# A change to a kernel

A Trainium2 kernel in Tile. Each change is traced through the code before it is run; then its result is given, and at the end why.

## The inputs

From the reference program:

~~~python
D_MODEL = 1024
BATCH = 1
SEQ = 512
DEPTH = 2
F_WIDTH = D_MODEL
F_GROUP_DIM = 128
F_GROUPS = F_WIDTH // F_GROUP_DIM
RET_HEADS = 4
RET_DK = D_MODEL // RET_HEADS
RET_DV = D_MODEL // RET_HEADS
RET_QK = RET_HEADS * RET_DK
RET_V = RET_HEADS * RET_DV
CHUNK = 128
ROPE_BASE = 10000.0
DECAY_OFFSET_FWD = 0.0
DECAY_OFFSET_BWD = 0.5
D_FF = 2816
CONV_WIDTH = 3
N_MOD = 6
EPS = 1e-6
IN_SIZES = (F_WIDTH, RET_QK, RET_QK, RET_V, RET_V, D_MODEL, D_MODEL)
D_IN = F_WIDTH + 2 * RET_QK + 2 * RET_V + 2 * D_MODEL
DEPTH_2 = 1
CTX_LEN = 256
GRID_W = 64
N_MOD_2 = 9
M_HEADS = 4
M_HD = 128
M_W = M_HEADS * M_HD
CONV_W = 3
POOL_WINDOWS = (2, 4, 8, 16)
POOL_GROUPS = len(POOL_WINDOWS)
POOL_W = 512
POOL_GW = POOL_W // POOL_GROUPS
MIX_W = M_W + POOL_W
M_COLS = 3 * M_W + 4 * M_HEADS
IN_COLS = M_COLS + POOL_W
_drawn_inputs = setup_inputs
def setup_inputs(seed=0):
    out = dict(first_inputs(seed))
    for name, value in second_inputs(seed + 1).items():
        if name != "x":
            out[name + "_2"] = value
    return out
def setup_inputs(seed=0):
    import zlib
    import numpy as np
    out = dict(_drawn_inputs(seed))
    spreads = {}
    factors = {'norm1_g': 6.387,
     'norm2_g': 5.009,
     'conv_b': 5.343,
     'conv_b_2': 3.691,
     'i_bias_2': 8.0,
     'head_norm_2': 4.978}
    for name, (base, spread) in spreads.items():
        noise = np.random.default_rng([zlib.crc32(name.encode()), seed]).standard_normal(out[name].shape)
        drawn = base * np.exp(spread * noise) if base else spread * noise
        out[name] = __import__('jax').numpy.asarray(drawn.astype(out[name].dtype))
    for name, factor in factors.items():
        out[name] = (out[name] * factor).astype(out[name].dtype)
    return out
~~~

## The kernel

This version passes the check below. Parts that the changes do not touch are left out, as marked.

~~~python
import math
from contextlib import ExitStack
import numpy as np
import concourse.bass as bass
import concourse.tile as tile
from concourse import mybir
from concourse._compat import with_exitstack
from concourse.masks import make_identity
F32 = mybir.dt.float32
F32R = mybir.dt.float32r
BF16 = mybir.dt.bfloat16
I32 = mybir.dt.int32
AF = mybir.ActivationFunctionType
ALU = mybir.AluOpType
PSUM = bass.MemoryType.PSUM
P = 128
D = 1024
KD = D // P
S = 512
DEPTH = 2
DFF = 2816
NPAIR = DFF // P
HEADS = 4
CTX = 256
T2 = CTX + S
EPS = 1e-6
# ... lines 27 to 29 left out
HALVES = [(0, 256), (256, 512)]
RGUESS = 1596981248.0
RA, RB, RC, RD = -3.957985960161154, 4.58417016965793, -0.8428823065236795, 1.486394837158597
LEAD = 0.3741598747514828
WMAX = 1056
COLS = [
# ... lines 36 to 40 left out
COFF = {}
# ... lines 42 to 45 left out
NCOLS = _o
@with_exitstack
def tile_two_blocks(ctx: ExitStack, tc: tile.TileContext, I, out):
    nc = tc.nc
    pe, act, dve, pool_e, sp = nc.tensor, nc.scalar, nc.vector, nc.gpsimd, nc.sync
    cst = ctx.enter_context(tc.tile_pool(name="cst", bufs=1))
    xp = ctx.enter_context(tc.tile_pool(name="xp", bufs=1))
    wp = ctx.enter_context(tc.tile_pool(name="wp", bufs=4))
    hp = ctx.enter_context(tc.tile_pool(name="hp", bufs=8))
    tp = ctx.enter_context(tc.tile_pool(name="tp", bufs=6))
    crs = ExitStack()
    crp = crs.enter_context(tc.tile_pool(name="crp", bufs=1, side="right"))
    pp = ctx.enter_context(tc.tile_pool(name="pp", bufs=6, space=PSUM))
    sp_ = ctx.enter_context(tc.tile_pool(name="spp", bufs=2, space=PSUM))
    dp = ctx.enter_context(tc.tile_pool(name="dp", bufs=1, space=bass.MemoryType.DRAM))
    uid = [0]
    def nm(s):
        uid[0] += 1
        return f"{s}_{uid[0]}"
    def T(n=S, tag="t", pool=None, dt=F32, p=P, bufs=None):
        t = (pool or tp).tile([p, n], dt, tag=tag, name=nm(tag), bufs=bufs)
        return t
    def PS(n=S, tag="mm"):
        pool = pp if tag == "mm" else sp_
        return pool.tile([P, 512], F32, tag=tag, name=nm(tag))[:, :n]
    def f(ap):
        return ap.bitcast(F32)
    ident = cst.tile([P, P], F32, name="ident")
    make_identity(nc, ident)
    identL = cst.tile([P, P], F32, name="identL")
    dve.tensor_scalar(identL, ident, LEAD, None, op0=ALU.mult)
    meanc = cst.tile([P, 3], F32, name="meanc")
# ... lines 78 to 80 left out
    zero = cst.tile([1, P], BF16, name="zero")
    dve.memset(zero, 0.0)
    def col(name, i):
        o = COFF[name] + i
        return cols[:, o:o + 1]
    bgq = []
    bgr = [0.0, 0.0]
    def wload(src, n, p=P, eng=None, per=1):
        raw = wp.tile([P, WMAX], F32, tag="raw", name=nm("raw"), bufs=4)
        sp.dma_start(raw[:p, :n] if per == 1 else raw[:p, :n].rearrange("p (m c) -> p m c", m=per), src)
        w = wsplit(raw[:p, :n], n, p, eng)
        bgr[0] += bgr[1]
        while bgr[0] >= 1.0:
            bgr[0] -= 1.0
            if bgq:
                bgq.pop(0)()
        return w
    def wsplit(raw, n, p=P, eng=None):
        hi = wp.tile([P, WMAX], F32R, tag="whi", name=nm("whi"))
        lo = wp.tile([P, WMAX], F32R, tag="wlo", name=nm("wlo"))
        act.activation(hi[:p, :n], raw, AF.Copy)
        (eng or dve).tensor_tensor(lo[:p, :n], raw, f(hi[:p, :n]), op=ALU.subtract)
        return hi[:p, :n], lo[:p, :n]
    def whold(src, n, slots):
        raw = wp.tile([P, WMAX], F32, tag="raw", name=nm("raw"), bufs=4)
        sp.dma_start(raw[:, :n], src)
        hi, lo = slots()
        act.activation(hi, raw[:, :n], AF.Copy)
        dve.tensor_tensor(lo, raw[:, :n], f(hi), op=ALU.subtract)
        return hi, lo
    def wk(w, k, width=P):
        return w[0][:, k * width:(k + 1) * width], w[1][:, k * width:(k + 1) * width]
    def split(src, hi, lo, eng=None):
        act.activation(hi, src, AF.Copy)
        (eng or dve).tensor_tensor(lo, src, f(hi), op=ALU.subtract)
    def mm(outs, ws, first=True, last=True, more=False):
        if more:
            first = False
        n = len(ws)
        for k, (wh, wl) in enumerate(ws):
            for ps, r in outs:
                pe.matmul(ps, lhsT=wh, rhs=r[k][0], start=first and k == 0, stop=False, skip_group_check=more)
                pe.matmul(ps, lhsT=wh, rhs=r[k][1], start=False, stop=False, skip_group_check=more)
            for ps, r in outs:
                pe.matmul(ps, lhsT=wl, rhs=r[k][0], start=False, stop=last and k == n - 1,
                          skip_group_check=more)
    def rsqrt_small(m, n, tag="sy"):
# ... lines 128 to 144 left out
    def mean_sq(parts, n):
        nt = n // P
        pm = PS(nt, "sm")
        pe.matmul(pm, lhsT=zero, rhs=zero[:, 0:nt], start=True, stop=False)
        for i, (sq, mc) in enumerate(parts):
            for t in range(nt):
                pe.matmul(pm[:, t:t + 1], lhsT=sq[:, t * P:(t + 1) * P], rhs=meanc[:, mc:mc + 1],
                          start=False, stop=i == len(parts) - 1 and t == nt - 1)
        return pm
    def bcast(y, n):
        pr = PS(n, "sm")
        for t in range(n // P):
            pe.matmul(pr[:, t * P:(t + 1) * P], lhsT=y[:, t:t + 1].to_broadcast([P, P]), rhs=identL,
                      start=True, stop=True)
        return pr
    def rstd_bcast(parts, n):
        return bcast(rsqrt_small(mean_sq(parts, n), n // P), n)
    def sumsq(tiles, n, scale=None, tail=2, na=1):
        both = T() if scale else T(S, "acc", bufs=1)
        parts = [both[:, i * n:(i + 1) * n] for i in range(na)]
        for k, t in enumerate(tiles):
# ... lines 166 to 181 left out
    def cut(tiles, c):
        return [t[:, c[0]:c[1]] for t in tiles]
    def hslots(n, tags=("hh", "hl"), pool=None):
        return [((pool or hp).tile([P, n], F32R, tag=tags[0], name=nm(tags[0]), bufs=8),
                 (pool or hp).tile([P, n], F32R, tag=tags[1], name=nm(tags[1]), bufs=8)) for _ in range(KD)]
    def scale_shift(tiles, R, G, SH, h, c):
        n = c[1] - c[0]
        for k, t in enumerate(tiles):
            hi, lo = h[k][0][:, c[0]:c[1]], h[k][1][:, c[0]:c[1]]
            tt = T()[:, :n]
            dve.scalar_tensor_tensor(tt, t, G(k), R, op0=ALU.mult, op1=ALU.mult)
            act.activation(hi, tt, AF.Identity, bias=SH(k))
            dve.scalar_tensor_tensor(lo, tt, SH(k), f(hi), op0=ALU.add, op1=ALU.subtract)
    def norm_part(tiles, c, G, SH, h, tail=1):
        xs = cut(tiles, c)
        R = rstd_bcast(sumsq(xs, c[1] - c[0], tail=tail), c[1] - c[0])
        scale_shift(xs, R, G, SH, h, c)
    def silu_row(src, pool):
        b = pool.tile([P, D], F32, tag="crow", name=nm("crow"))
        sg = wp.tile([P, WMAX], F32, tag="raw", name=nm("csig"), bufs=4)[:, :D]
        sp.dma_start(b, src.to_broadcast([P, D]))
        act.activation(sg, b, AF.Sigmoid)
        dve.tensor_tensor(b, b, sg, op=ALU.mult)
        return b
    def modcols(src, dsts, idx, raws=None):
        for n_, i in enumerate(idx):
            if raws:
                raw = raws[n_]
            else:
                raw = wp.tile([P, WMAX], F32, tag="raw", name=nm("ada"), bufs=4)
# ... lines 212 to 218 left out
    def drain_bg(rate):
        while bgq:
            bgq.pop(0)()
        bgr[1] = rate
    def mcols(r, c):
        return [(hi[:, c[0]:c[1]], lo[:, c[0]:c[1]]) for hi, lo in r]
    def mtiles(srcs, rhs, parts, ws=None, mid=None):
        ws = ws or [wload(s_, D) for s_ in srcs]
        pss = [PS() for _ in srcs]
        for c in parts:
            for w, ps in zip(ws, pss):
                mm([(ps[:, c[0]:c[1]], mcols(rhs, c))], [wk(w, k) for k in range(KD)])
                if mid and ps is pss[1]:
                    mid()
                    mid = None
        return pss
    def whole(hl, n):
        t = T()[:, :n]
        dve.tensor_tensor(t, f(hl[0]), f(hl[1]), op=ALU.add)
        return t
    def combos(B, slot, out_, ks, n, third=True):
        for k in ks:
            b11, b12 = whole(B[0][k], n), whole(B[1][k], n)
# ... lines 242 to 244 left out
            if third:
                dve.tensor_tensor(b12, b22, b12, op=ALU.subtract)
            t2 = T()[:, :n]
            dve.tensor_tensor(t2, b22, t1, op=ALU.subtract)
            b21 = whole(B[2][k], n)
            dve.tensor_tensor(b21, b21, t2, op=ALU.subtract)
            for i_, t in ((0, t1), (1, t2), (2, b12), (3, b21)):
                if third or i_ != 2:
                    out_[i_].append(slot())
                    split(t, *out_[i_][-1])
    def third(B, out_, n):
        for k in range(4):
            b12, b22 = whole(B[1][k], n), whole(B[3][k], n)
            dve.tensor_tensor(b22, b22, b12, op=ALU.subtract)
            out_[2].append(B[1][k])
            split(b22, *B[1][k])
    def quad_w(srcs):
        ra, rb = (wp.tile([P, WMAX], F32, tag="raw", name=nm("raw"), bufs=4)[:, :D] for _ in (0, 1))
# ... lines 263 to 266 left out
        A = wsplit(ra, D)
        dve.tensor_tensor(rb[:, 0:S], ra[:, 0:S], rb[:, 0:S], op=ALU.subtract)
        dve.tensor_tensor(ra[:, 0:S], w1, ra[:, 0:S], op=ALU.subtract)
        S12 = [wp.tile([P, WMAX], F32R, tag=t_, name=nm(t_)) for t_ in ("whi", "wlo")]
        for i, src in ((1, ra[:, 0:S]), (0, w1)):
            split(src, *(t_[:, i * S:(i + 1) * S] for t_ in S12))
        dve.tensor_tensor(ra[:, S:D], ra[:, S:D], ra[:, 0:S], op=ALU.subtract)
        S3A = wsplit(rb, D)
        S4 = wsplit(ra[:, S:D], S)
        return A, S12, S3A, S4
    def quad(w, B, tc_, n, mid=None):
        T1, T2, T3, T4 = tc_
        B11, _, B21, B22 = B
        A, S12, S3A, S4 = w
        def four(w, o_):
            return [wk(w, 4 * o_ + k) for k in range(4)]
        pa, pb, pc = PS(n), PS(n), PS(n)
        if 2 * n <= S:
            t, u2 = T(), T()[:, n:2 * n]
            s1, u3 = t[:, 0:n], t[:, n:2 * n]
        else:
            s1, u2, u3 = (T()[:, :n] for _ in range(3))
        mm([(pa, B11)], four(A, 0))
        act.activation(s1, pa, AF.Copy)
        mm([(pb, T2)], four(S12, 1))
        dve.tensor_tensor(u2, s1, pb, op=ALU.add)
        mm([(pc, T1)], four(S12, 0))
        mm([(pb, T3)], four(S3A, 0), more=True)
        dve.tensor_tensor(u3, s1, pb, op=ALU.add)
        dve.tensor_tensor(u3, u3, pc, op=ALU.add)
        mm([(pa, B21)], four(A, 1), more=True)
        mm([(pb, T4)], four(S3A, 1), more=True)
        if mid:
            mid()
        dve.tensor_tensor(s1, s1, pb, op=ALU.add)
        mm([(pc, B22)], four(S4, 0), more=True)
        dve.tensor_tensor(u2, u2, pc, op=ALU.add)
        return pa, u2, t if 2 * n <= S else s1, u3
    def head_ws(up, nh):
        return {(j, half): wload(up[half * NPAIR + j], D, eng=pool_e) for j in range(nh) for half in (0, 1)}
    def ffn(segs, up, down, groups, act_fn, sink, fp, bufs, heads, tails, hold=True,
            ws=None, start=None, before_tail=None, mid=None, defer=False, seven=None, ahead=2):
        order = []
        for j in range(NPAIR):
            order.append(("p", 0, j))
            for gi, (a, b) in enumerate(groups[:-1]):
                if min(b + ahead, NPAIR) - 1 == j:
                    order.append(("d", gi, 0))
        hid = {}
        nh, hparts = heads
        first = {}
        ws = ws or head_ws(up, nh)
        ws = {jh: [wk(w, k) for k in range(KD)] for jh, w in ws.items()}
        xs_ = ExitStack()
        xw = None
        for j, half in [(j, half) for j in range(nh) for half in (0, 1)]:
            if (j, half) not in ws:
                xw = xw or xs_.enter_context(tc.tile_pool(name=nm("dw"), bufs=1, side="right"))
                raw = wp.tile([P, WMAX], F32, tag="raw", name=nm("raw"), bufs=4)
                sp.dma_start(raw[:, :D], up[half * NPAIR + j])
                ws[j, half] = []
                for i in (0, 1):
                    hl = [xw.tile([P, S], F32R, name=nm("dw")) for _ in (0, 1)]
                    split(raw[:, i * S:(i + 1) * S], *hl, eng=pool_e)
                    ws[j, half] += [wk(hl, k) for k in range(4)]
        for si, c in hparts:
            for j in range(nh):
                for half in (0, 1):
                    if (j, half, si) not in first:
                        first[j, half, si] = PS(segs[si][0])
                    mm([(first[j, half, si][:, c[0]:c[1]], mcols(segs[si][1], c))],
                       ws[j, half])
                if mid:
                    mid()
# ... lines 341 to 345 left out
        def hid_slots(hl=None):
            hl = hl or [fp.tile([P, total], F32R, tag=t_, name=nm("dh"), bufs=bufs) for t_ in ("dh0", "dl0")]
            at = [sum(n for n, _ in segs[:si]) for si in range(len(segs))]
            return hl, [tuple(t[:, o:o + n] for t in hl) for o, (n, _) in zip(at, segs)]
        some = {}
        def down_w(m, a, b, eng=None):
            nb = (b - a) * P
            per = D // nb
            if per < 2:
                return wload(down[m][:, a * P:b * P], nb, eng=eng)
            if m % per == 0:
                some[a] = wload(down[m:m + per, :, a * P:b * P].rearrange("m p c -> p m c"), per * nb, eng=eng, per=per)
            o = m % per * nb
            return tuple(t[:, o:o + nb] for t in some[a])
        ready = {}
        def quad_prep(j):
            ready[j] = quad_w([up[j], up[NPAIR + j]])
        for at, (kind, gi, j) in enumerate(order):
            coming = None
            if seven and at + 1 < len(order) and order[at + 1][0] == "p" and order[at + 1][2] >= nh + 2:
                coming = lambda j=order[at + 1][2]: quad_prep(j)
            if kind == "p" and seven and nh <= j < nh + 2:
                seven["sums"](j - nh)
            if kind == "p" and seven and j == nh + 2 and "third" in seven:
# ... lines 370 to 401 left out
        held = []
        hs_ = ExitStack()
        if hold:
            tw = hs_.enter_context(tc.tile_pool(name=nm("tw"), bufs=8))
            held = [whold(down[m][:, a * P:b * P], nb,
                          lambda: [tw.tile([P, nb], F32R, tag=t_, name=nm(t_)) for t_ in ("twh", "twl")])
# ... lines 408 to 411 left out
        for ti, (si, c, after) in enumerate(tails):
            def tail_ws(m):
                return held[m] if hold else down_w(m, a, b, pool_e if si else dve)
            def tail_mm(m, w, ps, k0, k1):
                mm([(ps, mcols([hid[j][si] for j in range(a + k0, a + k1)], c))],
                   [wk(w, k) for k in range(k0, k1)], first=k0 == 0, last=k1 == b - a)
# ... lines 418 to 438 left out
    def x_tile(dt=F32):
        return xp.tile([P, KD * S], dt, tag="x", name=nm("xb"))
    def x_cols(t):
        return [t[:, k * S:(k + 1) * S] for k in range(KD)]
# ... lines 443 to 446 left out
    stp = sts.enter_context(tc.tile_pool(name="stp", bufs=6, side="right"))
    def ada_load(i):
        t = stp.tile([P, D], F32, tag="ada", name=nm("ada"))
        sp.dma_start(t, I["adaT"][0][i])
        return t
    ada = {i: ada_load(i) for i in (8, 0)}
    cols = cst.tile([P, NCOLS], F32, name="cols")
    sp.dma_start(cols, I["cols"])
    mods = []
    for l in range(DEPTH):
        raw = cst.tile([P, 48], F32, name=f"modr{l}")
        mod = cst.tile([P, 48], F32, name=f"mod{l}")
        g1 = cst.tile([P, 16], F32, name=f"gm{l}")
        mods.append((raw, mod, g1))
    def mod1(l, idx, raws=None):
        modcols(I["adaT"][l], [(crow, mods[l][0], 48)], idx, raws)
    def fin1(l, a, b):
        raw, mod, gm = mods[l]
        o = COFF["adab"] + l * 48
        dve.tensor_tensor(mod[:, a:b], raw[:, a:b], cols[:, o + a:o + b], op=ALU.add)
        for c0, gname, dst in ((8, "n1g", 0), (32, "n2g", 8)):
            if a <= c0 < b:
                go = COFF[gname] + l * 8
                dve.scalar_tensor_tensor(gm[:, dst:dst + 8], mod[:, c0:c0 + 8], 1.0,
                                         cols[:, go:go + 8], op0=ALU.add, op1=ALU.mult)
    def token_mix(l, h, after, before_tail, ws, mo, mp, mid=None):
        raw, mod, gm = mods[l]
        win = I["winT"][l]
        yr = []
        with tc.tile_pool(name=f"ret{l}", bufs=1) as rp:
            cosT = rp.tile([P, S], F32, name=nm("cosT"))
            sinT = rp.tile([P, S], F32, name=nm("sinT"))
            sp.dma_start(cosT, I["rope_c"])
            sp.dma_start(sinT, I["rope_s"])
            def qk_of(hd):
                srcs = [win[8 + 2 * hd], win[9 + 2 * hd], win[16 + 2 * hd], win[17 + 2 * hd]]
                if hd == 0 and l == 0:
                    return hq["qk0"]
                if hd == 0:
                    return mtiles(srcs, h, HALVES, ws, mid)
                return mtiles(srcs[:2], h, [(0, S)]) + mtiles(srcs[2:], h, [(0, S)])
            def yr_slot():
                return [mp.tile([P, S], F32R, tag=t_, name=nm(t_), bufs=8) for t_ in ("yrh", "yrl")]
            pend = []
            def rot(pss, nme):
                r = []
                for e in (0, 1):
                    m1, m2 = T(), T()
                    dve.tensor_tensor(m1, pss[0], cosT if e == 0 else sinT, op=ALU.mult)
                    dve.tensor_tensor(m2, pss[1], sinT if e == 0 else cosT, op=ALU.mult)
                    dve.tensor_tensor(m1, m1, m2, op=ALU.subtract if e == 0 else ALU.add)
                    hi = rp.tile([P, S], F32R, tag=f"{nme}h{e}", name=nm(nme))
                    lo = rp.tile([P, S], F32R, tag=f"{nme}l{e}", name=nm(nme))
                    split(m1, hi, lo)
                    r.append((hi, lo))
                return r
            def qk_rot(hd, qq=None):
                qk = qq + mtiles([win[16 + 2 * hd], win[17 + 2 * hd]], h, [(0, S)]) if qq else qk_of(hd)
                return rot(qk[:2], "q"), rot(qk[2:], "k")
            q, kk = qk_rot(0)
            for hd in range(HEADS):
                dm = rp.tile([P, 896], F32, tag="dm", name=nm("dm"))
# ... lines 509 to 511 left out
                for lt in range(4):
# ... lines 513 to 523 left out
                    hi = rp.tile([P, 256], F32R, tag="vh", name=nm("vh"), bufs=4)
                    lo = rp.tile([P, 256], F32R, tag="vl", name=nm("vl"), bufs=4)
# ... lines 526 to 531 left out
                def scores(lt):
                    ps = PS()
                    mm([(ps, q)], [(kk[e][0][:, lt * P:(lt + 1) * P], kk[e][1][:, lt * P:(lt + 1) * P])
                                   for e in (0, 1)])
                    t = T()
                    dve.tensor_tensor(t, ps, dm[:, 384 - P * lt:896 - P * lt], op=ALU.mult)
                    hi = rp.tile([P, S], F32R, tag="ph", name=nm("ph"), bufs=3)
                    lo = rp.tile([P, S], F32R, tag="pl", name=nm("pl"), bufs=3)
                    split(t, hi, lo)
                    return hi, lo
                def values(lt, pr):
                    for e in (0, 1):
                        mm([(py[e], [pr])], [(vt[lt][0][:, e * P:(e + 1) * P], vt[lt][1][:, e * P:(e + 1) * P])],
                           first=lt == 0, last=lt == 3)
                sg, prs = [], []
                for e in (0, 1):
# ... lines 548 to 554 left out
                    s_ = rp.tile([P, S], F32, tag=f"sg{e}", name=nm("sg"))
# ... lines 556 to 568 left out
                acc = rp.tile([P, S], F32, tag="acc", name=nm("acc"))
# ... lines 570 to 581 left out
                def norm_head(acc=acc, yg=yg):
                    R = rstd_bcast([(acc, 1)], S)
                    for e in (0, 1):
                        hi, lo = yr_slot()
                        dve.tensor_tensor(yg[e], yg[e], R, op=ALU.mult)
                        split(yg[e], hi, lo)
                        yr.append((hi, lo))
# ... lines 589 to 591 left out
        pq = mo.enter_context(tc.tile_pool(name=f"pq{l}", bufs=1))
        with tc.tile_pool(name=f"fou{l}", bufs=1) as fp:
            gt_ = fp.tile([P, 317], F32, name=nm("dftg"))
            sp.dma_start(gt_, I["dft_g"])
            tabs = []
            for n_ in ("dft_c", "dft_s"):
                raw = wp.tile([P, WMAX], F32, tag="raw", name=nm("raw"), bufs=4)
                sp.dma_start(raw[:, :516], I[n_])
                hi = fp.tile([P, 516], F32R, name=nm("tbh"))
                lo = fp.tile([P, 516], F32R, name=nm("tbl"))
                split(raw[:, :516], hi, lo)
                tabs.append((hi, lo))
            asp = [[fp.tile([P, 8, 2], F32R, name=nm("asp")) for _ in (0, 1)] for st in (0, 1)]
            first_s = fp.tile([P, 8, 2], F32, name=nm("firsts"))
            def seq(outs, src, tab):
                mm([(outs, [(tab[0][:, st * 258:(st + 1) * 258], tab[1][:, st * 258:(st + 1) * 258])
                            for st in (0, 1)])], src)
            def split_bias(ps, bias, p):
                hi = pq.tile([P, 258], F32R, name=nm("pqh"))
                lo = pq.tile([P, 258], F32R, name=nm("pql"))
                if bias is None:
                    split(ps, hi[:p], lo[:p])
                else:
                    act.activation(hi[:p], ps, AF.Identity, bias=bias)
                    dve.scalar_tensor_tensor(lo[:p], ps, bias, f(hi[:p]), op0=ALU.add, op1=ALU.subtract)
                return hi[:p], lo[:p]
            for half in (0, 1):
                uc = fp.tile([P, 4, 258], F32, tag="uc", name=nm("uc"))
                Ue, Uo = [], []
                for g in range(4):
# ... lines 622 to 625 left out
                    ue = fp.tile([P, 256], F32, tag="ue", name=nm("ue"), bufs=5)
                    uo = fp.tile([P, 256], F32, tag="uo", name=nm("uo"), bufs=5)
# ... lines 628 to 632 left out
                for st in (0, 1):
# ... lines 634 to 640 left out
                    for dst, c0 in ((Ac, 0), (As, 65)):
                        hi = fp.tile([P, 4, 63], F32R, tag="ah", name=nm("ah"), bufs=4)
                        lo = fp.tile([P, 4, 63], F32R, tag="al", name=nm("al"), bufs=4)
# ... lines 644 to 650 left out
                first = fp.tile([P, 2], F32, tag="first", name=nm("first"), bufs=2)
# ... lines 652 to 662 left out
            first = fp.tile([P, 2], F32, tag="first", name=nm("first"), bufs=2)
# ... lines 664 to 667 left out
        with tc.tile_pool(name=f"mrg{l}", bufs=1) as gp:
            mg = []
            for m in range(8):
                rw = wp.tile([P, WMAX], F32, tag="raw", name=nm("rwf"), bufs=4)
# ... lines 672 to 676 left out
                wfs = gp.tile([16, P], F32, tag="wfs", name=nm("wfs"), bufs=1)
                sp.dma_start(wfs, I["wfS"][l, m])
                wfsh = gp.tile([16, P], F32R, tag="wfsh", name=nm("wfsh"), bufs=1)
                wfsl = gp.tile([16, P], F32R, tag="wfsl", name=nm("wfsl"), bufs=1)
# ... lines 681 to 705 left out
                hi = gp.tile([P, S], F32R, name=nm("mgh"))
                lo = gp.tile([P, S], F32R, name=nm("mgl"))
                split(sa, hi, lo)
                mg.append((hi, lo))
            def out_part(m, w, k0, c):
                ps = PS(c[1] - c[0])
                mm([(ps, mcols(mg[k0:k0 + 4], c))], [wk(w, k) for k in range(4)])
                dve.scalar_tensor_tensor(x[m][:, c[0]:c[1]], ps, mod[:, 16 + m:17 + m],
                                         x[m][:, c[0]:c[1]], op0=ALU.mult, op1=ALU.add)
            for m in range(8):
                out_part(m, wload(I["woutT"][l, m][:, 0:512], 512), 0, (0, S))
            held = [whold(I["woutT"][l, m][:, 512:1024], 512,
                          lambda: [mp.tile([P, S], F32R, tag=t_, name=nm(t_), bufs=8) for t_ in ("yrh", "yrl")])
# ... lines 719 to 728 left out
    def conv(ps, wname, bname, wi, bi, n, taps):
        t = T()[:, :n]
        act.activation(t, ps, AF.Identity, bias=col(bname, bi), scale=col(wname, taps[1] + wi))
        dve.scalar_tensor_tensor(t[:, 1:n], ps[:, 0:n - 1], col(wname, taps[0] + wi), t[:, 1:n],
                                 op0=ALU.mult, op1=ALU.add)
        dve.scalar_tensor_tensor(t[:, 0:n - 1], ps[:, 1:n], col(wname, taps[2] + wi), t[:, 0:n - 1],
                                 op0=ALU.mult, op1=ALU.add)
        return t
    c2rows = []
    m2r = cst.tile([P, 2, 72], F32, name="m2r")
    m2 = cst.tile([P, 2, 72], F32, name="m2")
    G2 = cst.tile([P, 2, 24], F32, name="G2")
    Z2 = cst.tile([P, 2, 24], F32, name="Z2")
    def mod2(i):
        if not c2rows:
            c2rows.append(silu_row(I["c2"], crp))
        if i < 40 and len(c2rows) < 2:
            c2rows.append(silu_row(I["cc"], hq["pool"]))
        modcols(I["wmodT"], [(c2rows[0], m2r[:, 0, :], 72)] + ([(c2rows[1], m2r[:, 1, :], 40)] if i < 40 else []), [i])
    hq = {}
    def n1(l):
        raw, mod, gm = mods[l]
        hq["h"] = hslots(S)
        return lambda c: norm_part(x, c, lambda k: gm[:, k:k + 1], lambda k: mod[:, k:k + 1], hq["h"])
    def n2(l):
        raw, mod, gm = mods[l]
        hq["h"] = hslots(S)
        return lambda c: norm_part(x, c, lambda k: gm[:, 8 + k:9 + k], lambda k: mod[:, 24 + k:25 + k], hq["h"])
# ... lines 757 to 773 left out
    fgG = cst.tile([P, 8], F32, name="fgG")
# ... lines 775 to 795 left out
    def start0(mp):
        raw, mod, gm = mods[0]
# ... lines 798 to 805 left out
        R = rstd_bcast([(acc, 0)], S)
# ... lines 807 to 809 left out
        def first_w(m):
            w = wload(win[m], D, eng=pool_e if m % 2 else dve)
            wks.append([wk(w, k) for k in range(KD)])
        def held_w(m):
            rw = wp.tile([P, WMAX], F32, tag="raw", name=nm("raw"), bufs=4)
            sp.dma_start(rw[:, :D], win[m])
            ks = []
            for j in (0, 1):
                hi, lo = (mp.tile([P, S], F32R, tag=t_, name=nm(t_), bufs=8) for t_ in ("yrh", "yrl"))
                split(rw[:, j * S:(j + 1) * S], hi, lo)
                ks += [wk((hi, lo), k) for k in range(4)]
            wks.append(ks)
# ... lines 822 to 856 left out
    for l in range(DEPTH):
        raw, mod, gm = mods[l]
        mo = ExitStack()
        mp = mo.enter_context(tc.tile_pool(name=f"mix{l}", bufs=1))
# ... lines 861 to 875 left out
        def after_mix(c):
            if nxt[0] is None:
                nxt[0] = n2(l)
            nxt[0](c)
        nextw = {}
        def before_mix_tail():
            drain_bg(0.0)
            nextw["ffn"] = head_ws(I["upT"][l], 2)
        mid = token_mix(l, h, after_mix, before_mix_tail, hq.get("ws"), mo, mp, mid)
        h = hq["h"]
        def start_ffn():
            if l == 0:
                for i in range(48):
                    bgq.append(lambda i=i: mod1(1, [i]))
                bgq.append(lambda: fin1(1, 0, 48))
            else:
                for i in range(40):
                    bgq.append(lambda i=i: mod2(i))
            bgr[1] = 0.8 if l == 0 else 0.68
        def before_ffn_tail():
            drain_bg(0.0)
            if l == 0:
                hq["ws"] = [wload(I["winT"][1][m], D) for m in (8, 9, 16, 17)]
            else:
                hq["ws"] = head_ws(I["up2T"][0], 2)
        def geglu(pa, pb, j, n):
            taps = [l * 132 + i * 44 for i in range(3)]
            a = conv(pa, "convw", "convb", j, l * 44 + j, n, taps)
            b = conv(pb, "convw", "convb", 22 + j, l * 44 + 22 + j, n, taps)
            act.activation(a, a, AF.Gelu)
            dve.tensor_tensor(a, a, b, op=ALU.mult)
            return a
        def sink1(si, m, ps, c, first):
            dve.scalar_tensor_tensor(x[m][:, c[0]:c[1]], ps, mod[:, 40 + m:41 + m], x[m][:, c[0]:c[1]],
                                     op0=ALU.mult, op1=ALU.add)
        nx = [None]
        def after_ffn(c, l=l, nx=nx):
            if l == 0:
                if nx[0] is None:
                    nx[0] = n1(1)
                nx[0](c)
            else:
                between(c)
        hd_ = (3, [(0, c) for c in HALVES])
        with tc.tile_pool(name=f"ffn{l}", bufs=1) as fp:
# ... lines 921 to 924 left out
    def pre(tiles, c, w_, j, h):
        norm_part(tiles, c, lambda k: G2[:, w_, 8 * j + k:8 * j + k + 1],
                  lambda k: m2[:, w_, 24 * j + k:24 * j + k + 1], h)
    def post(tiles, zt, c, w_, j, tail=2, on_dve=()):
        n = c[1] - c[0]
        zs, xs = cut(zt, c), cut(tiles, c)
        R = rstd_bcast(sumsq(zs, n, tail=tail), n)
        for k in range(KD):
            dve.scalar_tensor_tensor(zs[k], zs[k], Z2[:, w_, 8 * j + k:8 * j + k + 1], R,
                                     op0=ALU.mult, op1=ALU.mult)
            (dve if k in on_dve else pool_e).tensor_tensor(xs[k], xs[k], zs[k], op=ALU.add)
    def swiglu(pa, pb, j, n):
        s_ = T()[:, :n]
        act.activation(s_, pa, AF.Sigmoid)
        dve.tensor_tensor(s_, s_, pa, op=ALU.mult)
        dve.tensor_tensor(s_, s_, pb, op=ALU.mult)
        return s_
    def swiglu_quad(pa, c12, c21, c22, hl):
        n = hl[0].shape[1] // 2
        one = 2 * n <= S
# ... lines 945 to 955 left out
    def sink2(zs):
        def go(si, m, ps, c, first):
            zz = zs[si][m][:, c[0]:c[1]]
            if first:
                act.activation(zz, ps, AF.Copy)
            else:
                dve.tensor_tensor(zz, zz, ps, op=ALU.add)
        return go
    CC = (0, CTX)
    crs.close()
    cps = ExitStack()
    cp = cps.enter_context(tc.tile_pool(name="ctxp", bufs=1, side="right"))
    xcs = ExitStack()
    xcp = xcs.enter_context(tc.tile_pool(name="xcp", bufs=1, side="right"))
    def xc_tile(dt=F32):
        return xcp.tile([P, KD * CTX], dt, tag="xc", name=nm("xcb"))
    def xc_load(t):
        for k in range(KD):
            sp.dma_start(t[:, k * CTX:(k + 1) * CTX], I["ctxT"][:, k * CTX:(k + 1) * CTX])
        return [t[:, k * CTX:(k + 1) * CTX] for k in range(KD)]
# ... lines 976 to 979 left out
    xd = dp.tile([P, KD * S], F32, name="xd")
    def mid2(rest=mid):
        rest()
        pre(xc, CC, 1, 0, hc)
        for k in range(KD):
            for i_ in (0, 1):
                act.activation(hr[k][i_][:, 0:S - N3], f(h[k][i_][:, N3:S]), AF.Copy)
        for xs, r1, n in later:
            R1 = bcast(r1, n)
            for k in range(KD):
                dve.scalar_tensor_tensor(xs[k], xs[k], col("fing", k), R1, op0=ALU.mult, op1=ALU.mult)
        for k in range(KD):
            sp.dma_start(xd[:, k * S:(k + 1) * S], x[k])
# ... lines 993 to 996 left out
    zcp = zcs.enter_context(tc.tile_pool(name="zcp", bufs=1, side="right"))
    z = [zcp.tile([P, S], F32, name=nm("z")) for k in range(KD)]
    zc = [zcp.tile([P, CTX], F32, name=nm("zc")) for k in range(KD)]
    with tc.tile_pool(name="ffa", bufs=1) as fp:
        def lat_end(c):
            if hn2[0] is None:
                hn2[0] = hslots(S)
            post(x, z, c, 0, 0)
            pre(x, c, 0, 1, hn2[0])
        def ctx_end(c):
            post(xc, zc, c, 1, 0)
        qs = ExitStack()
        qp = qs.enter_context(tc.tile_pool(name="qp", bufs=1, side="right"))
        tz = qp.tile([P, 9 * N3], F32R, name=nm("tc"))
        places = []
        def slot():
            if not places:
                for t, n in ((xc_tile(F32R), KD * CTX), (x_tile(F32R), KD * S), (tz, 9 * N3)):
                    places.extend(t[:, o:o + N3] for o in range(0, n - N3 + 1, N3))
            return places.pop(), places.pop()
        Ts = [[], [], [], []]
        B = [mcols(h[0:4], (0, N3)), hr[0:4], mcols(h[4:8], (0, N3)), hr[4:8]]
        def sums(i):
            combos(B, slot, Ts, (2 * i, 2 * i + 1), N3, third=False)
        def reload():
            x[:] = x_cols(x_tile())
            for k in range(KD):
                sp.dma_start(x[k], xd[:, k * S:(k + 1) * S])
            xc[:] = xc_load(xc_tile())
# ... lines 1026 to 1035 left out
    with tc.tile_pool(name="ml", bufs=1) as mp, tc.tile_pool(name="ml2", bufs=1) as mp2:
        rows = mp.tile([36, 2], F32, name="rowc")
        sp.dma_start(rows, I["rowc"])
        dmk = mp.tile([P, 2, P], F32, name="dmk")
        sp.dma_start(dmk, I["dmk2"])
        wq = mp.tile([P, 4, P], F32, name="wq")
        wkk = mp.tile([P, 4, P], F32, name="wkk")
        sp.dma_start(wq, I["wq"])
        sp.dma_start(wkk, I["wk"])
        va = [mp.tile([P, 4, 130], F32, name=f"va{t}") for t in range(6)]
        gt = mp.tile([P, 6, 2, 36], F32, name="gt")
# ... lines 1047 to 1049 left out
        aT = mp.tile([P, 6, 36], F32, name="aT")
        eT = mp.tile([P, 4, 36], F32, name="eT")
        Mh = mp.tile([36, S], F32R, name="Mh")
        Ml = mp.tile([36, S], F32R, name="Ml")
        idr = mp.tile([36, 36], F32R, name="idr")
        act.activation(idr, ident[:36, :36], AF.Copy)
        so = [mp2.tile([P, S], F32, name=nm("so")) for _ in range(4)]
        us = [mp2.tile([P, T2], F32, name=nm("us")) for _ in range(4)]
        mixp = [None] * 8
        def mix_slot(m):
            mixp[m] = (hp.tile([P, S], F32R, tag="hh", name=nm("mxh"), bufs=8),
                       hp.tile([P, S], F32R, tag="hl", name=nm("mxl"), bufs=8))
            return mixp[m]
        def lhs(t, k):
            if t < 2:
                return tuple(a[:, t * P:(t + 1) * P] for a in hc[k])
            return tuple(a[:, (t - 2) * P:(t - 1) * P] for a in h[k])
        def values2(t, half, wv):
            ps = PS(264)
            for k in range(KD):
# ... lines 1070 to 1083 left out
        def pool_out(g):
            ps = PS()
            pe.matmul(ps, lhsT=wpl[:, g, :], rhs=pools[g], start=True, stop=True)
            t = T()
            act.activation(t, ps, AF.Identity, scale=col("pscale", g))
            split(t, *mix_slot(4 + g))
# ... lines 1090 to 1096 left out
        for half in (1, 0):
# ... lines 1098 to 1100 left out
        gp = pls.enter_context(tc.tile_pool(name="poolp", bufs=1))
        wpl = gp.tile([P, 4, P], F32, name="wpl")
        sp.dma_start(wpl, I["wpool"])
        pools = []
        for g, win in enumerate((2, 4, 8, 16)):
# ... lines 1106 to 1108 left out
            u = gp.tile([P, S], F32, tag="pu", name=nm("pu"), bufs=4)
# ... lines 1110 to 1113 left out
            a = gp.tile([P, 8, 80], F32, tag="pa", name=nm("pa"))
            pool_e.memset(a, 0.0)
            pool_e.tensor_copy(a[:, :, lo:lo + 64], u.rearrange("p (r c) -> p r c", r=8))
            b = gp.tile([P, 24, 64], F32, tag="pb", name=nm("pb"))
# ... lines 1118 to 1145 left out
        act.activation(gc, gc, AF.Exp, scale=-1.0)
# ... lines 1147 to 1152 left out
        act.activation(gb, gb, AF.Exp, scale=-1.0)
        def natural(dst, src):
            dve.tensor_copy(dst[0:32], src[0:32])
            for a, b in segs:
                dve.tensor_copy(dst[32:36, a:b], src[32:36, a:b][:, ::-1])
        for o_, ps in zip(so, mtiles([I["win2T"][4 + m] for m in range(4)], h, [(0, S)])):
# ... lines 1159 to 1162 left out
        natural(ga, gb)
        def by_token(src, dst, t0, nt):
            pt = PS(36 * nt, "sm")
            for t in range(nt):
                pe.matmul(pt[:, t * 36:(t + 1) * 36], lhsT=src[:, (t0 + t) * P:(t0 + t + 1) * P],
                          rhs=ident[:36, :36], start=True, stop=True)
            dve.tensor_copy(dst.rearrange("p t r -> p (t r)"), pt)
# ... lines 1170 to 1185 left out
        zx = mp2.tile([P, S], F32, name="zx")
        with tc.tile_pool(name="hd", bufs=1) as gp:
            def ex_tiles(hd):
                if hd % 2:
                    return [gp.tile([P, S], F32, tag="ex", name=nm("ex"), bufs=12) for _ in range(12)]
                both = [wp.tile([P, WMAX], F32R, tag=t_, name=nm("exw")) for _ in range(3) for t_ in ("whi", "wlo")]
                return [f(b_[:, j * S:(j + 1) * S]) for b_ in both for j in (0, 1)]
            def head_in(hd):
                q = gp.tile([P, S], F32, tag="q", name=nm("q"), bufs=2)
                kt = gp.tile([P, T2], F32, tag="k", name=nm("k"), bufs=2)
# ... lines 1196 to 1217 left out
                for i in range(6):
                    for d in (0, 1):
# ... lines 1220 to 1225 left out
                        else:
                            j = i - 2
                            act.activation(e[:, j * P:(j + 1) * P], md[:, j * P:(j + 1) * P], AF.Exp,
                                           bias=bias, scale=-1.0)
                            a, b = ((j + 1) * P, S) if d == 0 else (0, j * P)
                            if b > a:
                                act.activation(e[:, a:b], pm[:, a:b], AF.Exp, bias=bias, scale=-1.0)
                        ex[d].append(e)
                    ps = PS()
                    pe.matmul(ps, lhsT=kt[:, i * P:(i + 1) * P], rhs=q, start=True, stop=True)
                    for d in (0, 1):
                        if i < 2:
# ... lines 1238 to 1244 left out
            def head_sum(hd, ex):
                hn = gp.tile([P, 4, P], F32, tag="hn", name=nm("hn"), bufs=2)
                ss = T(8, "ss", bufs=2)[:, 0:4]
                for t in range(4):
# ... lines 1249 to 1256 left out
                    pv = po.rearrange("p (d c) -> p d c", d=2)
                    act.activation(dn2, pv[:, :, 128], AF.Copy)
                    dve.scalar_tensor_tensor(dn, dn2, -1.0, dn2, op0=ALU.mult, op1=ALU.max)
                    dve.tensor_tensor(dn, dn, eT[:, t, hd::32], op=ALU.max)
# ... lines 1261 to 1272 left out
            def head_out(hd, hn):
                pt = PS()
                for t in range(4):
                    pe.matmul(pt[:, t * P:(t + 1) * P], lhsT=hn[:, t, :], rhs=identL, start=True, stop=True)
                t_ = T()
                dve.scalar_tensor_tensor(t_, pt, col("hnorm", hd), so[hd], op0=ALU.mult, op1=ALU.mult)
                split(t_, *mix_slot(hd))
            ex = head_in(0)
            for hd in range(HEADS):
                hn = head_sum(hd, ex)
                if hd + 1 < HEADS:
                    ex = head_in(hd + 1)
                    head_out(hd, hn)
            z = [t_[:, 0:S] for t_ in us] + so[0:3] + [zx]
            sk = sink2([z])
            def out_part(m, w, k0, c):
                ps = PS(c[1] - c[0])
                mm([(ps, mcols(mixp[k0:k0 + 4], c))], [wk(w, k) for k in range(4)])
                sk(0, m, ps, c, k0 == 4)
            for m in range(KD):
                out_part(m, wload(I["wout2T"][m][:, 512:1024], 512), 4, (0, S))
                if m == 2:
                    head_out(3, hn)
        with tc.tile_pool(name="wo", bufs=1) as gp:
            held = [whold(I["wout2T"][m][:, 0:512], 512,
                          lambda: [gp.tile([P, S], F32R, tag=t_, name=nm(t_), bufs=8) for t_ in ("woh", "wol")])
                    for m in range(KD)]
            headw = head_ws(I["up2T"][1], 2)
            hlast = [(hp.tile([P, S], F32R, tag="hh", name=nm("hh"), bufs=8),
                      hp.tile([P, S], F32R, tag="hl", name=nm("hl"), bufs=8)) for _ in range(4)] + mixp[0:4]
            def out_end(c):
                post(x, z, c, 0, 1)
                pre(x, c, 0, 2, hlast)
            for m in range(KD):
                out_part(m, held[m], 0, HALVES[0])
            for m in range(KD):
                if m == 4:
                    out_end(HALVES[0])
                out_part(m, held[m], 0, HALVES[1])
            out_end(HALVES[1])
    zp = ctx.enter_context(tc.tile_pool(name="zp", bufs=1))
    z = [zp.tile([P, S], F32, name=nm("z")) for k in range(KD)]
    def finish(c):
        post(x, z, c, 0, 2, on_dve=(1, 3, 5, 7) if c[0] else ())
        for k in range(KD):
            (sp if k % 2 else act).dma_start(out[:, k * S + c[0]:k * S + c[1]], x[k][:, c[0]:c[1]])
    with tc.tile_pool(name="ffb", bufs=1) as fp:
        qs = ExitStack()
        qps = []
        def slot2():
            if not qps:
                qps.append(qs.enter_context(tc.tile_pool(name="qq", bufs=1, side="right")))
            return [qps[0].tile([P, 256], F32R, name=nm("tc")) for _ in (0, 1)]
        Ts2 = [[], [], [], []]
        B2 = [mcols(hlast[4 * i:4 * i + 4], c) for i in (0, 1) for c in HALVES]
        ffn([(S, hlast)], I["up2T"][1], I["down2T"][1], GROUPS3, swiglu, sink2([z]), fp, 8,
            (3, [(0, c) for c in HALVES]), [(0, c, finish) for c in HALVES], ws=headw,
            seven={"sums": lambda i: combos(B2, slot2, Ts2, (2 * i, 2 * i + 1), 256), "B": B2, "T": Ts2, "n": 256,
                   "fn": swiglu_quad, "end": qs.close})
def _consts():
# ... lines 1333 to 1354 left out
    c["dmask"] = dm
    p_, t_ = np.arange(P)[:, None], np.arange(P)[None, :]
    c["dmk2"] = np.stack([np.where(p_ > t_, 1e30, 0.0), np.where(p_ < t_, 1e30, 0.0)], 1)
    rc = np.zeros((4, P, 8, 64))
    for g, win in enumerate((2, 4, 8, 16)):
        lo, hi = win // 2, win - 1 - win // 2
        def cnt(n):
            t = np.arange(n)
            return np.minimum(t + hi, n - 1) - np.maximum(t - lo, 0) + 1.0
# ... lines 1364 to 1366 left out
def _mt(w):
    K, M = w.shape
    return w.reshape(K // P, P, M // P, P).transpose(2, 1, 0, 3).reshape(M // P, P, K)
def _colp(v):
    return v.reshape(-1, P).T
# ... lines 1372 to 1418 left out
def kernel(**inputs):
# ... lines 1420 to 1424 left out
    for name, a in arrays.items():
        aps[name] = nc.dram_tensor(name, a.shape, mybir.dt.from_np(a.dtype), kind="ExternalInput").ap()
    out = nc.dram_tensor("out", (P, KD * S), F32, kind="ExternalOutput").ap()
# ... lines 1428 to 1433 left out
~~~

## The check

Each version is built for the chip and then run in the instruction-level simulator with its race detector on. The run must end, and the outputs must be finite and agree with the reference within bounds. A version can fail by a data race, a semaphore race, a deadlock, NaN or inf, wrong values, a read of memory that it has not written, or a refusal by the build. The simulator fills memory that was never written with NaN and refuses most reads of bytes that still belong to an earlier tile. Tile gives a tile its slot at its first write; tiles of one tag take their slots in the order in which the code first writes them, while other ready work may be reordered; a deadlock over slots is found when the kernel is built. The race detector takes semaphore waits and drains, with what follows from them, as order. Queue order serves between TensorE's matmuls and transposes, except in the row-tile case below; on another engine it does not order a compute instruction's write after an earlier compute instruction's read, whatever the distance. It also counts as data races, when nothing orders them, two engines on one PSUM bank and 32-partition quadrant, reads included; two matmuls from different row tiles of one tiling mode into one bank and quadrant; and two Pool instructions in which different Q7 cores both read or both write the same 16 partitions, the cores being counted from each operand's start partition. A wait on an engine's compute instruction covers its earlier compute instructions. Most reads of SBUF or PSUM bytes last written under another tensor's name are refused, padding included.

## Change 1, to the kernel above

~~~diff
--- before.py
+++ after.py
@@ -85,21 +85,25 @@
         return cols[:, o:o + 1]
     bgq = []
     bgr = [0.0, 0.0]
-    def wload(src, n, p=P, eng=None, per=1):
+    def wload(src, n, p=P, eng=None, per=1, dma=False):
         raw = wp.tile([P, WMAX], F32, tag="raw", name=nm("raw"), bufs=4)
         sp.dma_start(raw[:p, :n] if per == 1 else raw[:p, :n].rearrange("p (m c) -> p m c", m=per), src)
-        w = wsplit(raw[:p, :n], n, p, eng)
+        w = wsplit(raw[:p, :n], n, p, eng, src if dma else None)
         bgr[0] += bgr[1]
         while bgr[0] >= 1.0:
             bgr[0] -= 1.0
             if bgq:
                 bgq.pop(0)()
         return w
-    def wsplit(raw, n, p=P, eng=None):
+    def wsplit(raw, n, p=P, eng=None, src=None):
         hi = wp.tile([P, WMAX], F32R, tag="whi", name=nm("whi"))
         lo = wp.tile([P, WMAX], F32R, tag="wlo", name=nm("wlo"))
         act.activation(hi[:p, :n], raw, AF.Copy)
-        (eng or dve).tensor_tensor(lo[:p, :n], raw, f(hi[:p, :n]), op=ALU.subtract)
+        if src is None:
+            (eng or dve).tensor_tensor(lo[:p, :n], raw, f(hi[:p, :n]), op=ALU.subtract)
+        else:
+            act.activation(lo[:p, :n], raw, AF.Copy, scale=-1.0)
+            pool_e.dma_start(lo[:p, :n], src, accum_op=ALU.add)
         return hi[:p, :n], lo[:p, :n]
     def whold(src, n, slots):
         raw = wp.tile([P, WMAX], F32, tag="raw", name=nm("raw"), bufs=4)
@@ -302,8 +306,8 @@
         mm([(pc, B22)], four(S4, 0), more=True)
         dve.tensor_tensor(u2, u2, pc, op=ALU.add)
         return pa, u2, t if 2 * n <= S else s1, u3
-    def head_ws(up, nh):
-        return {(j, half): wload(up[half * NPAIR + j], D, eng=pool_e) for j in range(nh) for half in (0, 1)}
+    def head_ws(up, nh, dma=False):
+        return {(j, half): wload(up[half * NPAIR + j], D, eng=pool_e, dma=dma) for j in range(nh) for half in (0, 1)}
     def ffn(segs, up, down, groups, act_fn, sink, fp, bufs, heads, tails, hold=True,
             ws=None, start=None, before_tail=None, mid=None, defer=False, seven=None, ahead=2):
         order = []
@@ -1285,30 +1289,36 @@
                     head_out(hd, hn)
             z = [t_[:, 0:S] for t_ in us] + so[0:3] + [zx]
             sk = sink2([z])
-            def out_part(m, w, k0, c):
+            def out_part(m, w, k0, c, w4=None):
                 ps = PS(c[1] - c[0])
-                mm([(ps, mcols(mixp[k0:k0 + 4], c))], [wk(w, k) for k in range(4)])
-                sk(0, m, ps, c, k0 == 4)
+                ks = list(range(k0, k0 + 4)) + ([4, 5, 6, 7] if w4 else [])
+                mm([(ps, mcols([mixp[k] for k in ks], c))],
+                   [wk(w, k) for k in range(4)] + ([wk(w4, k) for k in range(4)] if w4 else []))
+                sk(0, m, ps, c, k0 == 4 or w4 is not None)
+            wtwo = {}
+            def last_four(m):
+                if m % 2 == 0:
+                    wtwo[0] = wload(I["wout2T"][m:m + 2, :, 512:1024].rearrange("m p c -> p m c"), D, per=2)
+                return tuple(t_[:, m % 2 * S:m % 2 * S + S] for t_ in wtwo[0])
             for m in range(KD):
-                out_part(m, wload(I["wout2T"][m][:, 512:1024], 512), 4, (0, S))
-                if m == 2:
+                out_part(m, last_four(m), 4, HALVES[0])
+                if m == 3:
                     head_out(3, hn)
         with tc.tile_pool(name="wo", bufs=1) as gp:
             held = [whold(I["wout2T"][m][:, 0:512], 512,
                           lambda: [gp.tile([P, S], F32R, tag=t_, name=nm(t_), bufs=8) for t_ in ("woh", "wol")])
                     for m in range(KD)]
-            headw = head_ws(I["up2T"][1], 2)
-            hlast = [(hp.tile([P, S], F32R, tag="hh", name=nm("hh"), bufs=8),
-                      hp.tile([P, S], F32R, tag="hl", name=nm("hl"), bufs=8)) for _ in range(4)] + mixp[0:4]
+            hlast = mixp
             def out_end(c):
                 post(x, z, c, 0, 1)
                 pre(x, c, 0, 2, hlast)
             for m in range(KD):
                 out_part(m, held[m], 0, HALVES[0])
             for m in range(KD):
-                if m == 4:
+                if m == 2:
                     out_end(HALVES[0])
-                out_part(m, held[m], 0, HALVES[1])
+                out_part(m, held[m], 0, HALVES[1], last_four(m))
+            headw = head_ws(I["up2T"][1], 2, True)
             out_end(HALVES[1])
     zp = ctx.enter_context(tc.tile_pool(name="zp", bufs=1))
     z = [zp.tile([P, S], F32, name=nm("z")) for k in range(KD)]
~~~

### Trace

1. The hunks in order:
   - `wload`/`wsplit` gain `dma`/`src`. With `src` set, `lo` is written by ScalarE as the negated copy, then by a Pool-queue accumulating DMA from DRAM. Tags: `raw`, `whi`, `wlo`, 4 slots each.
   - `head_ws` gains `dma` and passes it on.
   - `out_part` gains `w4`. `last_four` loads two `m` at once into `whi`/`wlo`. The first loop covers only `HALVES[0]`, and `head_out(3, hn)` moves from m == 2 to m == 3.
   - `hlast = mixp` replaces four new `hh`/`hl` pairs plus `mixp[0:4]`. `out_end(HALVES[0])` moves to m == 2. The second loop contracts over eight k. `headw` moves after that loop and uses `dma=True`.

2. Default path of `wsplit`: `src if dma else None` gives None for every old caller, so the subtract on `eng or dve` is unchanged. `quad_w` calls of the form `wsplit(ra, D)` leave `src` at None. Closed.

3. Arithmetic of the DMA path. `hi` is raw rounded to F32R. `act.activation(lo[:p, :n], raw, AF.Copy, scale=-1.0)` rounds -raw, which equals -hi if rounding is symmetric in sign. `pool_e.dma_start(lo, src, accum_op=ALU.add)` then gives src - hi, the same residual as before. `src` is `up[half * NPAIR + j]`, the same DRAM block the sync queue loaded into `raw[:, :1024]`, shape [128, 1024]; both sides match.

4. Is the DMA legal? The Trainium skill's DMA page allows accumulate only on the GpSimd queue, and allows a cast only there too, counting any float32r destination as a cast. The issuer here is Pool, so both rules hold. Each row is 1024 contiguous elements, under the 2048 the page gives for the inline adder. Whether the source could be rounded before the add, which would leave a residual near 0, is not stated by the skill. That is a residual risk and not a finding.

5. Is the accumulate ordered? The same page warns that an accumulating DMA loses another write of the same bytes landing between its read and its write, unless the earlier access is waited for. Writers of `lo` are the ScalarE copy, then this DMA. Both name the same `lo` tile, so Tile's tracked write-after-write makes the DMA wait for the ScalarE instruction, and the matmuls in `ffn` read `lo` after the DMA's completion. Each `lo` is one tile with one accumulate, so no two accumulates share bytes. No destination element repeats. The first write of `lo` covers all 128 x 1024 elements, so no NaN is read by the add.

6. Operands of `last_four`. `I["wout2T"][m:m + 2, :, 512:1024].rearrange("m p c -> p m c")` is [128, 2, 512]; the destination with per=2 is `raw[:, :1024]` viewed as [128, 2, 512]. The SBUF side steps partitions only in dim 0. 1024 is below WMAX 1056. For m = 0 the slice is 0:512, for m = 1 it is 512:1024, and for m = 7 it is 512:1024 of the load made at m = 6. `wk(w, k)` for k 0..3 stays inside 512 columns.

7. `out_part` indices. First loop: k0 = 4, w4 None, ks = [4,5,6,7], four weights; ps is 256 columns. Held loop on `HALVES[0]`: ks = [0..3]. Second loop: ks = [0..3,4..7], weights held four then w4 four; `mm` has n = 8, start at k = 0 only, stop at k = 7. `mcols` slices the matching eight pairs. One bank each.

8. The `first` flag and z. First loop: `k0 == 4` true, so z[m][:, 0:256] is copied. Held loop: false, so added. Second loop: w4 is not None, so z[m][:, 256:512] is copied once with the complete sum. Every z column is written before `post` reads it: `out_end(HALVES[0])` follows all eight of each loop on 0:256, and `out_end(HALVES[1])` follows m = 7. Nothing now adds into an unwritten right half.

9. `head_out(3, hn)` at m == 3: it writes `mixp[3]`, reads `so[3]` and `hn` from pool `hd`, which is still open. z uses `so[0:3]`, read earlier by heads 0 to 2, and `zx`; `so[3]` is not in z. `mixp[3]` is first read in the held loop. In order.

10. `hlast = mixp`: does `pre` overwrite columns still needed? At m == 2, `out_end(HALVES[0])` writes columns 0:256 of all eight pairs. Readers of columns 0:256 are the first loop (k 4..7) and the held loop (k 0..3), all traced earlier, so Tile orders these writes after those matmuls. The rest of the second loop, m = 2..7, reads columns 256:512 only. `out_end(HALVES[1])` writes 256:512 after m = 7. Column ranges are disjoint, so no half is lost. The old code needed new tiles for 4..7 only because those were finished; here no new `hh`/`hl` slot is requested.

11. Does `ffn` still receive the right tiles? `(S, hlast)` and `B2` use eight (hi, lo) pairs; `mixp` is a list of eight such tuples, all filled. `hlast` is bound before `out_end` runs. Index order 0..7 matches KD in `scale_shift`.

12. Slots of `whi`/`wlo`, four each. `ex_tiles` for head 2 takes three, read last in `head_sum(2)`, before the loops. First loop: four loads, each used by two `out_part` calls. Second loop: four more, at m = 0, 2, 4, 6; load number five waits for load one's matmuls, which are earlier. Then `headw` makes four loads and fills all slots; the first waits for the load at m = 0, the fourth for the load at m = 6, whose last reader is m = 7. All readers precede. Had `headw` stayed ahead of the second loop it would have blocked `last_four`; the move closes that. `ffn` has nh = 3, and the third pair comes from the `dw` pool and `raw` only, so the four live heads are not starved there.

13. Does the Pool queue form a cycle? The four DMAs wait for ScalarE copies, which wait for slots freed by m = 0..7 matmuls. Those depend on `held`, `mixp` and `last_four`, whose subtract is on VectorE. `post`'s Pool adds for `HALVES[0]` are traced before the DMAs and need x, z and R. No matmul of the second loop needs a Pool instruction after the DMAs. No cycle.

14. `raw`: per load one sync DMA, two ScalarE reads in the DMA path; the slot frees after both. `held` takes eight `raw` through four slots as before. `last_four` calls may step `bgr`, but `before_ffn_tail` calls `drain_bg(0.0)`; the unseen part of `ffn` is not needed, since no printed line queues work later.

15. Space: no new pool or tag appears; `hh`/`hl` demand falls. Bodies of `ffn`, `swiglu_quad` and `quad_w` are partly left out and untouched.

16. Weighing: no printed line gives a race, a cycle or an unwritten read. The riskiest new access is the accumulating cast DMA into `lo`, closed by its Pool issue and by both writers naming one tile. Next is `hlast = mixp`, closed by the disjoint halves. The forecast is a pass, with the builder's handling of F32R accumulation as the main doubt.

Verdict before the run: it passes the check (chance of passing: 75 in 100).

### Result

The version passed the check. It also gave the right result on a Trainium2 chip.

## Why change 1 passed

A near version deadlocked:

~~~text
DeadlockException: Deadlock detected!
Tile whi_4485_23427 (needed by I-23429, InstActivation from kernel.py::101) is waiting for a slot of tag 'whi' of pool 'wp' (bufs=4); all of that tag's slots are held by whi_4457_23283, whi_4460_23289, whi_4463_23295, whi_4466_23301.
Tile raw_4585_23943 (needed by I-23944, InstDMACopy from kernel.py::326) is waiting for a slot of tag 'raw' of pool 'wp' (bufs=4); all of that tag's slots are held by raw_4484_23425, raw_4525_23616, raw_4530_23674, raw_4535_23732.
[cut]
~~~

From that version to this one (the hunks that bear on the fault; 3 others are left out):

~~~diff
--- before.py
+++ after.py
@@ -1305,7 +1309,5 @@
                           lambda: [gp.tile([P, S], F32R, tag=t_, name=nm(t_), bufs=8) for t_ in ("woh", "wol")])
                     for m in range(KD)]
-            headw = head_ws(I["up2T"][1], 2)
-            hlast = [(hp.tile([P, S], F32R, tag="hh", name=nm("hh"), bufs=8),
-                      hp.tile([P, S], F32R, tag="hl", name=nm("hl"), bufs=8)) for _ in range(4)] + mixp[0:4]
+            hlast = mixp
             def out_end(c):
                 post(x, z, c, 0, 1)
@@ -1317,4 +1319,5 @@
                     out_end(HALVES[0])
                 out_part(m, held[m], 0, HALVES[1], last_four(m))
+            headw = head_ws(I["up2T"][1], 2, True)
             out_end(HALVES[1])
     zp = ctx.enter_context(tc.tile_pool(name="zp", bufs=1))
~~~

The change is riskiest in the four `whi`/`wlo` slots of pool `wp`. The second loop now calls `last_four(m)` at every m; the calls at m = 0, 2, 4 and 6 load, and each load takes one slot of each tag. `head_ws(I["up2T"][1], 2, True)` takes four more, and those stay held until `ffn` reads them. `ffn` reads the second half of `hlast` only after `out_end(HALVES[1])`, which needs every `out_part` of the second loop.

The deciding line is `headw = head_ws(I["up2T"][1], 2, True)`, now placed after that loop. The heads then take the slots of loads whose readers come earlier in the code.

The near version kept `headw` ahead of the loop. Its message shows `whi_4485_23427`, needed by a ScalarE activation, waiting while `whi_4457_23283` to `whi_4466_23301` hold all four slots. The counts that `nm` puts in the names fit: the four holders, three counts apart as successive `wload` calls are, are the four heads. After them come eight counts for the new `hlast` tiles and eight for the held loop's `PS`, so 4484 and 4485 are the load at m = 0. The heads wait for the loop and the loop waits for a slot. The `raw` wait follows: `raw_4484_23425` is that load's stage.

The unchanged kernel also had `headw` ahead of the loop, but there the loop read only `held[m]` and took no `whi`.

`hlast = mixp` holds because `out_end(HALVES[0])` writes columns 0:256 while the remaining matmuls read 256:512.

The trace in hindsight. The forecast was right. Step 12 decided it, naming both the slot hand-over and the block that the near version met.

Step 10 is false in "The old code needed new tiles for 4..7". The four new pairs were `hlast[0:4]`, and `hlast[4:8]` was `mixp[0:4]`; the finished `mixp[4:8]` only freed slots. The conclusion of disjoint columns stands.

Step 4's doubt, rounding of the source before the add, did no visible harm for these inputs, but the simulator pass and the right result on the chip show only outputs within bounds, not that the residual was kept. The order claimed in step 5 also passed the race detector. Step 12 leaned on `ffn`, which is partly left out, though the `dw` branch it needed is printed. Step 14 leaned on the call of `before_tail` in `ffn`, which is not printed.

To carry over. When a loop gains loads from a tag that preloaded weights share, count that tag's slots and check that the preloaded tiles' readers do not depend on the loop; if they do and the slots are full, move the preload after it.
